# A change to a kernel

A Trainium2 kernel in Tile. Each change is traced through the code before it is run; then its result is given, and at the end why.

## The inputs

From the reference program:

~~~python
D_MODEL = 1024
BATCH = 1
SEQ = 512
DEPTH = 2
MLA_HEADS = 8
MLA_NOPE = 64
MLA_ROPE = 32
MLA_V = 64
MLA_Q_RANK = 768
MLA_KV_RANK = 256
DSA_HEADS = 4
DSA_DIM = 64
IDX_HEADS = 8
IDX_DIM = 32
DSA_TOPK_MAX = 256
RET_HEADS = 4
RET_DK = 64
RET_DV = 64
RET_CHUNK = 128
D_FF = 4 * D_MODEL
ROPE_THETA = 10000.0
EPS = 1e-6
Q_BLOCK = 128
MIX_WIDTH = MLA_HEADS * MLA_V + DSA_HEADS * DSA_DIM + RET_HEADS * RET_DV
MLA_COLS = (MLA_Q_RANK, MLA_KV_RANK, MLA_ROPE)
DSA_COLS = (DSA_HEADS * DSA_DIM, DSA_DIM, DSA_DIM, IDX_HEADS * IDX_DIM, IDX_DIM, IDX_HEADS)
RET_COLS = (RET_HEADS * RET_DK, RET_HEADS * RET_DK, RET_HEADS * RET_DV, RET_HEADS * RET_DV)
SPLITS = MLA_COLS + DSA_COLS + RET_COLS
IN_WIDTH = sum(SPLITS)
kernel_name = 'hymba_mla_dsa_retention_block'
_drawn_inputs = setup_inputs
def setup_inputs(seed: int = 0) -> dict:
    key = jax.random.key(seed)
    ks = jax.random.split(key, 16)
    def nrm(k, shape, scale):
        return jax.random.normal(k, shape, jnp.float32) * scale
    def gain(k, shape):
        return 1.0 + 0.05 * jax.random.normal(k, shape, jnp.float32)
    return {
        'x': nrm(ks[0], (BATCH, SEQ, D_MODEL), 1.0),
        'g_mix': gain(ks[1], (DEPTH, D_MODEL)),
        'w_in': nrm(ks[2], (DEPTH, D_MODEL, IN_WIDTH), D_MODEL ** -0.5),
        'g_q': gain(ks[3], (DEPTH, MLA_Q_RANK)),
        'w_uq': nrm(ks[4], (DEPTH, MLA_Q_RANK, MLA_HEADS * (MLA_NOPE + MLA_ROPE)), MLA_Q_RANK ** -0.5),
        'g_kv': gain(ks[5], (DEPTH, MLA_KV_RANK)),
        'w_ukv': nrm(ks[6], (DEPTH, MLA_KV_RANK, MLA_HEADS * (MLA_NOPE + MLA_V)), MLA_KV_RANK ** -0.5),
        'g_ret': gain(ks[7], (DEPTH, RET_HEADS * RET_DV)),
        'w_out': nrm(ks[8], (DEPTH, MIX_WIDTH, D_MODEL), MIX_WIDTH ** -0.5),
        'g_mlp': gain(ks[9], (DEPTH, D_MODEL)),
        'w_ff1': nrm(ks[10], (DEPTH, D_MODEL, D_FF), D_MODEL ** -0.5),
        'w_ff2': nrm(ks[11], (DEPTH, D_FF, D_MODEL), D_FF ** -0.5),
        'g_final': gain(ks[12], (D_MODEL,)),
    }
def setup_inputs(seed=0):
    import zlib
    import numpy as np
    out = dict(_drawn_inputs(seed))
    spreads = {}
    factors = {'g_q': 8.0, 'g_kv': 3.972, 'g_ret': 2.814}
    for name, (base, spread) in spreads.items():
        noise = np.random.default_rng([zlib.crc32(name.encode()), seed]).standard_normal(out[name].shape)
        drawn = base * np.exp(spread * noise) if base else spread * noise
        out[name] = __import__('jax').numpy.asarray(drawn.astype(out[name].dtype))
    for name, factor in factors.items():
        out[name] = (out[name] * factor).astype(out[name].dtype)
    return out
~~~

## The kernel

This version passes the check below.

~~~python
from collections import deque
import numpy as np
import concourse.bass as bass
import concourse.tile as tile
from concourse import mybir
from concourse._compat import with_exitstack
F32 = mybir.dt.float32
FR = mybir.dt.float32r
BF = mybir.dt.bfloat16
AF = mybir.ActivationFunctionType
ALU = mybir.AluOpType
AX = mybir.AxisListType
P = 128
T = 512
NB = 4
DEPTH = 2
KD = 8
EPS = 1e-6
LAG = 4
TOPN = 6
PEB = 3
GB = 17
PB = 6
HP_W = 100
HP_E = 60
LP_T = 200
FT = 1
WB = 4
TOPK = 128
NEG = -1e30
GONE = -3e38
IDX_SCALE = (8 ** -0.5) * (32 ** -0.5)
A_SCALE = 96 ** -0.5
B_SCALE = 64 ** -0.5
G_MIX, G_MLP, G_Q, G_KV, G_RET, G_LAYER = 0, 8, 16, 22, 24, 26
G_FIN = DEPTH * G_LAYER
T_C64, T_S64, T_C32, T_S32, T_CM, T_SM, T_RQ, T_RK = 0, 1, 2, 3, 4, 5, 6, 10
@with_exitstack
def trunk_kernel(ctx, tc, xT, gains, win, wtk, wuq, wukv, wout, wff1, wff2, tabs, cf, cb, outT):
    nc = tc.nc
    PS = bass.MemoryType.PSUM
    one = ctx.enter_context(tc.tile_pool(name="one", bufs=1))
    sb = ctx.enter_context(tc.tile_pool(name="sb", bufs=1))
    pp = ctx.enter_context(tc.tile_pool(name="pp", bufs=1, space=PS))
    dp = ctx.enter_context(tc.tile_pool(name="dp", bufs=1, space=bass.MemoryType.DRAM))
    xd = [dp.tile([P, T], F32, name=f"xd{k}") for k in range(KD)]
    count = {"n": 0, "w": 0}
    def nm(s):
        count["n"] += 1
        return f"{s}_{count['n']}"
    def S(tag, bufs, shape=None, dt=F32):
        return sb.tile(shape or [P, T], dt, tag=tag, bufs=bufs, name=nm(tag))
    def g_(dt=F32, shape=None):
        return S("g", GB, shape, dt)
    def x_():
        return S("x", 8)
    def u_(dt=FR):
        return S("u", 16, None, dt)
    def qk_():
        return S("qk", 8, [P, 2, T], FR)
    def p_():
        return S("p", PB, [P, 2, T], FR)
    def v_(shape):
        return S("v", 4, shape, FR)
    def tiny(w, tag="tiny", bufs=8, dt=F32):
        return sb.tile([P, w], dt, tag=tag, bufs=bufs, name=nm(tag))
    def mm_ps():
        return pp.tile([P, T], F32, tag="mm", bufs=3, name=nm("mm"))
    def sc_ps():
        return pp.tile([P, T], F32, tag="sc", bufs=3, name=nm("sc"))
    def o_ps():
        return pp.tile([P, T], F32, tag="o", bufs=2, name=nm("o"))
    def R(ap):
        return ap.bitcast(F32)
    def mm(out, lhsT, rhs, start, stop):
        nc.tensor.matmul(out, lhsT, rhs, start=start, stop=stop)
    def mm3(out, ah, al, bh, bl, start, stop):
        mm(out, ah, bh, start, False)
        mm(out, ah, bl, False, False)
        mm(out, al, bh, False, stop)
    nc.scalar.preload_act_table_set("natural_log_exp_and_others")
    gn = one.tile([P, G_FIN + 8], F32, name="gn")
    nc.sync.dma_start(gn, gains)
    x = [x_() for k in range(KD)]
    for k in range(KD):
        nc.sync.dma_start(x[k], xT[k])
    cft = one.tile([P, 640], F32, name="cft")
    nc.sync.dma_start(cft, cf)
    ident, cmq, m01, blk = cft[:, 0:128], cft[:, 128:256], cft[:, 256:512], cft[:, 512:640]
    cbt = one.tile([P, 1024], BF, name="cbt")
    nc.sync.dma_start(cbt, cb)
    id4, cq256, ck256 = cbt[:, 0:512], cbt[:, 512:768], cbt[:, 768:1024]
    idb = cbt[:, 0:128]
    ones = one.tile([P, 1], F32, name="ones")
    nc.gpsimd.memset(ones, 1.0)
    epst = one.tile([P, 1], F32, name="epst")
    nc.gpsimd.memset(epst, EPS)
    def gcol(i):
        return gn[:, i : i + 1]
    mode = {"hi": "a", "lo": "v"}
    def copy_fr(out, src, eng):
        if eng == "a":
            nc.scalar.activation(out, src, AF.Copy)
        elif eng == "p":
            nc.gpsimd.tensor_scalar(out, src, 1.0, 1.0, op0=ALU.mult, op1=ALU.mult)
        else:
            nc.vector.tensor_copy(out, src)
    def wchunk(src, width, parts=2):
        with tc.high_priority(HP_W):
            return wchunk_(src, width, parts)
    def wchunk_(src, width, parts):
        raw = S("wr", 2, [P, 1024])[:, :width]
        nc.sync.dma_start(raw, src)
        res = []
        w = width // parts
        for c in range(parts):
            hi, lo = S("wh", WB, None, FR)[:, :w], S("wl", WB, None, FR)[:, :w]
            rc = raw[:, c * w : (c + 1) * w]
            n = count["w"]
            count["w"] += 1
            copy_fr(hi, rc, mode["hi"][n % len(mode["hi"])])
            if mode["lo"][n % len(mode["lo"])] == "v":
                nc.vector.tensor_sub(lo, rc, R(hi))
            else:
                nc.gpsimd.tensor_sub(lo, rc, R(hi))
            res.append((hi, lo))
        return res
    def gemm(wsrc, kk, acts):
        kk = list(kk)
        parts = 2 if len(kk) > 2 else 1
        ch = wchunk(wsrc, len(kk) * P, parts)
        out = mm_ps()
        per = len(kk) // parts
        for j, k in enumerate(kk):
            ah, al = acts[k]
            h, l = ch[j // per]
            js = slice(j % per * P, j % per * P + P)
            mm3(out, h[:, js], l[:, js], ah, al, j == 0, j == len(kk) - 1)
        return out
    def split(src, hi, lo, eng="a"):
        copy_fr(hi, src, eng)
        nc.vector.tensor_sub(lo, src, R(hi))
    def rsqrt4(v, w):
        l = tiny(w)
        nc.scalar.activation(l, v, AF.Ln)
        y = tiny(w)
        nc.scalar.activation(y, l, AF.Exp, scale=-0.5)
        a = tiny(w)
        nc.vector.tensor_mul(a, y, y)
        nc.vector.tensor_mul(a, a, v)
        nc.vector.tensor_scalar(a, a, -0.5, 1.5, op0=ALU.mult, op1=ALU.add)
        nc.vector.tensor_mul(y, y, a)
        return y
    def stats(ss, dim, r2=None):
        ps = sc_ps()
        for b in range(NB):
            mm(ps[:, b : b + 1], ss[:, b * P : (b + 1) * P], ones, True, True)
        v = tiny(4)
        if r2 is None:
            nc.vector.tensor_scalar(v, ps[:, :4], 1.0 / dim, EPS, op0=ALU.mult, op1=ALU.add)
        else:
            nc.vector.scalar_tensor_tensor(v, ps[:, :4], 1.0 / dim, r2, op0=ALU.mult, op1=ALU.mult)
            nc.vector.tensor_scalar(v, v, EPS, None, op0=ALU.add)
        return rsqrt4(v, 4)
    def bcast(y, out):
        ps = sc_ps()
        for b in range(NB):
            nc.tensor.transpose(ps[:, b * P : (b + 1) * P], y[:, b : b + 1].to_broadcast([P, P]), ident)
        nc.scalar.activation(out, ps, AF.Copy)
    def sumsq_add(ss, src, first):
        if first:
            nc.scalar.activation(ss, src, AF.Square)
        else:
            s = g_()
            nc.scalar.activation(s, src, AF.Square)
            nc.gpsimd.tensor_add(ss, ss, s)
    def make_u(xk, gc):
        uh, ul = u_(), u_()
        nc.scalar.activation(uh, xk, AF.Copy, scale=gc)
        nc.vector.scalar_tensor_tensor(ul, xk, gc, R(uh), op0=ALU.mult, op1=ALU.subtract)
        return uh, ul
    def table(i):
        t = g_()
        nc.sync.dma_start(t, tabs[i])
        return t
    def rope(z, ct, st, swaps):
        zs = g_()
        for dst, src in swaps:
            nc.sync.dma_start(zs[dst], z[src])
        nc.gpsimd.tensor_mul(z, z, ct)
        nc.gpsimd.tensor_mul(zs, zs, st)
        nc.vector.tensor_add(z, z, zs)
        return z
    half = [(slice(0, 64), slice(64, 128)), (slice(64, 128), slice(0, 64))]
    odd = [(slice(0, P, 2), slice(1, P, 2)), (slice(1, P, 2), slice(0, P, 2))]
    mixed = []
    for r0, w in ((0, 32), (64, 16), (96, 16)):
        mixed.append((slice(r0, r0 + w), slice(r0 + w, r0 + 2 * w)))
        mixed.append((slice(r0 + w, r0 + 2 * w), slice(r0, r0 + w)))
    k8 = list(range(8))
    ss = S("ss", 1)
    for k in range(KD):
        if k == 0:
            nc.scalar.activation(ss, x[0], AF.Square)
        else:
            s = g_()
            nc.scalar.activation(s, x[k], AF.Square)
            nc.vector.tensor_add(ss, ss, s)
    pend = deque()
    pvs = {}
    def push(f):
        pend.append(f)
        while len(pend) > LAG:
            pend.popleft()()
    def flush():
        while pend:
            pend.popleft()()
    def pv_step(i, ph, pl, vh, vl, done):
        q0 = P * min(i, 2)
        if i == 0:
            pvs["o"], pvs["l"], pvs["h"] = o_ps(), vl, ph
        o = pvs["o"]
        mm(o[:, q0:], vh, ph, i == 0, False)
        mm(o[:, q0:], vh, pl, False, False)
        if i > 0:
            mm(o[:, q0:], vl, ph, False, False)
        if i == NB - 1:
            mm(o, pvs["l"], pvs["h"], False, True)
            done(o)
    def recip(y, s):
        nc.scalar.activation(y, s, AF.Ln)
        nc.scalar.activation(y, y, AF.Exp, scale=-1.0)
        nc.gpsimd.tensor_mul(s, s, y)
    xsrc = xT
    for l in range(DEPTH):
        G0 = l * G_LAYER
        mode.update(hi="a", lo="vvp")
        u = [make_u(x[k], gcol(G0 + G_MIX + k)) for k in range(KD)]
        rtok = tiny(4, "rtok", 2)
        y = stats(ss, 1024)
        nc.vector.tensor_copy(rtok, y)
        rb = g_()
        bcast(rtok, rb)
        def win_tile(n):
            return gemm(win[l, n], k8, u)
        def scaled(ps):
            z = g_()
            with tc.high_priority(HP_E):
                nc.vector.tensor_mul(z, ps, rb)
            return z
        z = scaled(win_tile(0))
        z = rope(z, table(T_CM), table(T_SM), mixed)
        kmh, kml = S("km", 2, None, FR), S("km", 2, None, FR)
        split(z, kmh, kml)
        kst = g_(FR, [96, T])
        nc.sync.dma_start(R(kst[0:32]), R(kmh[96:128]))
        nc.sync.dma_start(R(kst[32:64]), R(kmh[96:128]))
        nc.sync.dma_start(R(kst[64:96]), R(kml[96:128]))
        nc.gpsimd.memset(R(kmh[96:97]), -1.0)
        ct, st = table(T_C32), table(T_S32)
        qst = []
        for t in range(2):
            z = rope(scaled(win_tile(1 + t)), ct, st, half)
            qh, ql = g_(FR), g_(FR)
            split(z, qh, ql)
            s = v_([96, 4, 384])
            nc.sync.dma_start(R(s[0:32]), R(qh[:, P:]))
            nc.sync.dma_start(R(s[32:64]), R(ql[:, P:]))
            nc.sync.dma_start(R(s[64:96]), R(qh[:, P:]))
            qst.append(s)
        vth, vtl = v_([P, NB, 384]), v_([P, NB, 384])
        nc.gpsimd.memset(R(vth[:, :, 0:64]), 1.0)
        nc.gpsimd.memset(R(vtl[:, :, 0:64]), 0.0)
        wtok = tiny(32, "wtok", 1)
        tps = [mm_ps(), mm_ps(), o_ps(), o_ps()]
        for c in range(3):
            nk = min(3, KD - 3 * c)
            for j, (h_, l_) in enumerate(wchunk(wtk[l, c][:, : nk * 328], nk * 328, nk)):
                k = 3 * c + j
                ah, al = u[k]
                for b in range(NB):
                    bs = slice(b * P, (b + 1) * P)
                    mm3(tps[b][:, :328], ah[:, bs], al[:, bs], h_, l_, k == 0, k == KD - 1)
        for b in range(NB):
            o = tps[b]
            z = g_()
            with tc.high_priority(HP_E):
                nc.scalar.activation(z[:, :328], o[:, :328], AF.Copy, scale=rtok[:, b : b + 1])
            nc.vector.tensor_scalar(wtok[:, b * 8 : b * 8 + 8], z[:, 320:328], IDX_SCALE, None, op0=ALU.mult)
            mu = tiny(4)
            zv = z[:, 64:320].rearrange("p (h d) -> p h d", h=4)
            nc.vector.tensor_reduce(mu, zv, axis=AX.X, op=ALU.add)
            nc.vector.tensor_scalar(mu, mu, 1.0 / 64, None, op0=ALU.mult)
            nc.vector.tensor_sub(zv, zv, mu.rearrange("p (h o) -> p h o", o=1).to_broadcast([P, 4, 64]))
            split(z[:, :320], vth[:, b, 64:384], vtl[:, b, 64:384])
        mix = [(None, None)] * 8
        fill_top, fill_ret = deque(), deque()
        maskadd = [cq256, None, None, None]
        accs = [None]
        for j in range(1, NB):
            n = P * (j + 1)
            acc = g_()[:, :n]
            for h in range(8):
                ps = sc_ps()[:, :n]
                mm(ps, qst[h // 4][:, h % 4, (j - 1) * P : j * P], kst[:, :n], True, True)
                r = g_()[:, :n]
                nc.scalar.activation(r, ps, AF.Relu)
                wcol = wtok[:, j * 8 + h : j * 8 + h + 1]
                if h == 0:
                    nc.vector.tensor_scalar(acc, r, wcol, None, op0=ALU.mult)
                else:
                    nc.vector.scalar_tensor_tensor(acc, r, wcol, acc, op0=ALU.mult, op1=ALU.add)
            nc.vector.tensor_add(acc[:, j * P :], acc[:, j * P :], cmq)
            accs.append(acc)
        def top_round(j):
            with tc.high_priority(-LP_T):
                m8 = tiny(8, "m8", 6)
                nc.vector.max(m8, accs[j])
                nc.vector.match_replace(out=accs[j], in_to_replace=m8, in_values=accs[j], imm_value=GONE)
        def top_mask(j):
            ma = S(f"ma{j}", 1, [P, P * (j + 1)], BF)
            nc.vector.tensor_scalar(ma, accs[j], -2e38, NEG, op0=ALU.is_gt, op1=ALU.mult)
            maskadd[j] = ma
        for _ in range(TOPK // 8):
            for j in range(1, NB):
                fill_top.append((top_round, j))
        for j in range(1, NB):
            fill_top.append((top_mask, j))
        def filler(n_top, n_ret):
            for q, n in ((fill_top, n_top), (fill_ret, n_ret)):
                for _ in range(n):
                    if q:
                        f, *a = q.popleft()
                        f(*a)
        rqk = []
        sgs = [None, None]
        rts = [None, None]
        def rq_tile(pr, base, tb):
            z = rope(scaled(win_tile(base + pr)), table(tb + 2 * pr), table(tb + 2 * pr + 1), odd)
            a = qk_()
            split(z, a[:, 0], a[:, 1])
            rqk.append(a)
        def ret_score(pr, e, i):
            rq, rk = rqk[2 * pr], rqk[2 * pr + 1]
            rows = slice(64 * e, 64 * e + 64)
            q0 = P * min(i, 2)
            n = T - q0
            ps = sc_ps()[:, :n]
            ks = slice(i * P, (i + 1) * P)
            mm3(ps, rk[rows, 0, ks], rk[rows, 1, ks], rq[rows, 0, q0:], rq[rows, 1, q0:], True, True)
            pt = p_()[:, :, :n]
            ph, pl = pt[:, 0], pt[:, 1]
            split(ps, ph, pl)
            w = P if i < 3 else 2 * P
            mb = m01[:, 2 * P - w :].rearrange("p (o n) -> p o n", o=1).to_broadcast([P, 2, w])
            nc.gpsimd.tensor_mul(pt[:, :, :w], R(pt[:, :, :w]), mb)
            cs = slice(128 + P * pr, 256 + P * pr)
            push(lambda: pv_step(i, ph, pl, vth[:, i, cs], vtl[:, i, cs], lambda o: ret_done(pr, e, o)))
        def ret_done(pr, e, o):
            rows = slice(64 * e, 64 * e + 64)
            if e == 0:
                rts[pr] = g_()
            rt = rts[pr]
            nc.scalar.activation(rt[rows], o[rows], AF.Copy)
            if e == 0:
                return
            sg = sgs[pr]
            sq = g_()
            nc.scalar.activation(sq, rt, AF.Square)
            ps = sc_ps()
            mm(ps, blk, sq, True, True)
            yv = g_()
            nc.scalar.activation(yv, ps, AF.Ln, bias=epst)
            nc.scalar.activation(yv, yv, AF.Exp, scale=-0.5)
            nc.gpsimd.tensor_mul(sq, yv, yv)
            nc.vector.scalar_tensor_tensor(sq, ps, EPS, sq, op0=ALU.add, op1=ALU.mult)
            nc.gpsimd.tensor_scalar(sq, sq, -0.5, 1.5, op0=ALU.mult, op1=ALU.add)
            nc.gpsimd.tensor_mul(yv, yv, sq)
            nc.vector.scalar_tensor_tensor(rt, rt, gcol(G0 + G_RET + pr), yv, op0=ALU.mult, op1=ALU.mult)
            nc.gpsimd.tensor_mul(rt, rt, sg)
            mh, ml = g_(FR), g_(FR)
            split(rt, mh, ml)
            mix[6 + pr] = (mh, ml)
        dq = []
        def aq_tile(t):
            a = (qk_(), qk_())
            dq.append(a)
            nc.gpsimd.memset(R(a[0][64:96]), 0.0)
            z = rope(scaled(win_tile(9 + t)), table(T_C64), table(T_S64), half)
            qh, ql = g_(FR), g_(FR)
            split(z, qh, ql)
            nc.sync.dma_start(R(a[0][0:64]), R(qh))
            nc.sync.dma_start(R(a[1][0:64]), R(ql))
        def rg_tile(pr):
            sg = scaled(win_tile(7 + pr))
            e = g_()
            nc.vector.tensor_scalar(e, sg, -80.0, -1.0, op0=ALU.max, op1=ALU.mult)
            nc.scalar.activation(e, e, AF.Exp)
            nc.gpsimd.tensor_scalar(e, e, 1.0, 1.0, op0=ALU.mult, op1=ALU.add)
            nc.vector.reciprocal(e, e)
            nc.gpsimd.tensor_mul(sg, sg, e)
            sgs[pr] = sg
        class LowRank:
            def __init__(self, n0, cnt, gc, dim):
                self.n0, self.cnt, self.gc, self.dim = n0, cnt, gc, dim
                self.raws = []
                self.s2 = None
            def tile(self, t):
                if t == 0:
                    self.s2 = S("ss", 1)
                ps = win_tile(self.n0 + t)
                z = x_()
                nc.scalar.activation(z, ps, AF.Copy)
                sumsq_add(self.s2, z, t == 0)
                self.raws.append(z)
            def factor(self):
                r2 = tiny(4)
                nc.vector.tensor_mul(r2, rtok, rtok)
                y = stats(self.s2, self.dim, r2)
                f = tiny(4)
                nc.vector.tensor_mul(f, y, rtok)
                self.fb = g_()
                bcast(f, self.fb)
            def convert(self):
                res = []
                for t in range(self.cnt):
                    z = self.raws[t]
                    nc.vector.scalar_tensor_tensor(z, z, gcol(self.gc + t), self.fb, op0=ALU.mult, op1=ALU.mult)
                    h_, l_ = u_(), u_()
                    split(z, h_, l_, "a")
                    res.append((h_, l_))
                return res
        rq_tile(0, 3, T_RQ)
        filler(FT, 0)
        rq_tile(0, 5, T_RK)
        filler(FT, 0)
        for e in range(2):
            for i in range(NB):
                fill_ret.append((ret_score, 0, e, i))
        rq_tile(1, 3, T_RQ)
        filler(FT, 1)
        rq_tile(1, 5, T_RK)
        filler(FT, 1)
        for e in range(2):
            for i in range(NB):
                fill_ret.append((ret_score, 1, e, i))
        for t in range(2):
            rg_tile(t)
            filler(FT, 1)
        for t in range(2):
            aq_tile(t)
            filler(FT, 1)
        kv = LowRank(11, 2, G0 + G_KV, 256)
        for t in range(2):
            kv.tile(t)
            filler(FT, 1)
        kv.factor()
        cq = LowRank(13, 6, G0 + G_Q, 768)
        for t in range(6):
            cq.tile(t)
            filler(FT, 1)
        filler(0, 16)
        flush()
        cq.factor()
        kvn = kv.convert()
        uq = cq.convert()
        aug = [96, 32]
        rrow = [slice(64, 96), slice(0, 32)]
        krows = [slice(0, 97), slice(0, 128)]
        prow = [slice(0, 96), slice(0, 128)]
        mk = [(qk_(), qk_()) for _ in range(2)]
        mq = {}
        for e in range(2):
            if e:
                nc.gpsimd.memset(R(mk[e][0][32:64]), 0.0)
                nc.gpsimd.memset(R(mk[e][1][32:64]), 0.0)
            nc.gpsimd.memset(R(mk[e][0][aug[e] : aug[e] + 1]), -1.0)
            for i, km in enumerate((kmh, kml)):
                for pr in range(2):
                    nc.sync.dma_start(R(mk[e][i][rrow[e], pr]), R(km[64:96]))
        vv = []
        wk = []
        def round_head(rd):
            vh, vl = v_([P, NB, 2, 192]), v_([P, NB, 2, 192])
            for pr in range(2):
                nc.gpsimd.memset(R(vh[:, :, pr, 64:128]), 1.0)
                nc.gpsimd.memset(R(vl[:, :, pr, 64:128]), 0.0)
            vv.append((vh, vl))
            z = g_()
            ps = gemm(wuq[l, 4 + rd], range(6), uq)
            nc.scalar.activation(z, ps, AF.Copy)
            z = rope(z, table(T_C32), table(T_S32), half)
            rh, rl = g_(FR), g_(FR)
            split(z, rh, rl)
            wk.append((rh, rl))
            ((wkh, wkl),) = wchunk(wukv[l, rd][:, 512:], 512, 1)
            for b in range(NB):
                ps = mm_ps()[:, :256]
                for k in range(2):
                    ah, al = kvn[k]
                    vs = slice(k * 256, 256 + k * 256)
                    mm3(ps, ah[:, b * P : (b + 1) * P], al[:, b * P : (b + 1) * P], wkh[:, vs], wkl[:, vs],
                        k == 0, k == 1)
                dsth = vh[:, b].rearrange("p r (e d) -> p r e d", e=3)[:, :, 0:3:2]
                dstl = vl[:, b].rearrange("p r (e d) -> p r e d", e=3)[:, :, 0:3:2]
                src = ps.rearrange("p (r e d) -> p r e d", r=2, e=2)
                nc.scalar.activation(dsth, src, AF.Copy)
                nc.vector.tensor_sub(dstl, src, R(dsth))
        def pair_q(gp):
            rd, pr = divmod(gp, 2)
            psq = gemm(wuq[l, gp], range(6), uq)
            psk = gemm(wukv[l, rd][:, pr * 256 : pr * 256 + 256], range(2), kvn)
            for e in range(2):
                mq[gp, e] = q = (S("x", 8, None, FR), S("x", 8, None, FR))
                for i in range(2):
                    if e:
                        nc.gpsimd.memset(R(q[i][32:64]), 0.0)
                    nc.sync.dma_start(R(q[i][rrow[e]]), R(wk[rd][i][2 * pr + e : 128 : 4]))
            mtp = tiny(8)
            for e in range(2):
                rows = slice(64 * e, 64 * e + 64)
                q = mq[gp, e]
                split(psq[rows], q[0][rows], q[1][rows])
                split(psk[rows], mk[e][0][rows, pr], mk[e][1][rows, pr])
                kr = prow[e]
                ps = sc_ps()
                for j in range(2):
                    o = ps[:, 256 * j : 256 * j + 256]
                    mm(o, q[0][kr, j * P : (j + 1) * P], mk[e][0][kr, pr, :256], True, False)
                    if j == 0:
                        mm(o, idb, cq256, False, True)
                    else:
                        mm(o[:, P:], idb, cq256[:, :P], False, True)
                nc.vector.tensor_reduce(mtp[:, 4 * e : 4 * e + 2],
                                        ps.rearrange("p (j k) -> p j k", j=2), axis=AX.X, op=ALU.max)
                for j in (2, 3):
                    n = P * (j + 1)
                    ps = sc_ps()[:, :n]
                    mm(ps, q[0][kr, j * P : (j + 1) * P], mk[e][0][kr, pr, :n], True, False)
                    mm(ps[:, j * P :], idb, cq256[:, :P], False, True)
                    nc.vector.tensor_reduce(mtp[:, 4 * e + j : 4 * e + j + 1], ps, axis=AX.X, op=ALU.max)
            ps = sc_ps()
            nc.tensor.transpose(ps[0:8, 0:P], mtp, ident)
            mr = sb.tile([16, P], FR, tag="mr", bufs=2, name=nm("mr"))
            nc.scalar.activation(mr[0:8], ps[0:8, 0:P], AF.Copy)
            for e in range(2):
                nc.sync.dma_start(R(mq[gp, e][0][aug[e] : aug[e] + 1]), R(mr[4 * e : 4 * e + 4]))
        oss = {}
        def pair_done(gp, e, o):
            s = oss[gp] if e else g_()
            oss[gp] = s
            nc.scalar.activation(s[64 * e : 64 * e + 64], o[64 - 64 * e : 128 - 64 * e], AF.Copy)
            oss[gp, e] = o
            if e == 0:
                return
            y = g_()
            recip(y, s)
            for e in range(2):
                rows = slice(64 * e, 64 * e + 64)
                nc.vector.tensor_mul(y[rows], oss[gp, e][rows], y[rows])
            nc.vector.scalar_tensor_tensor(s, s, 2.0, y, op0=ALU.subtract, op1=ALU.mult)
            mt_ = qk_()
            mh, ml = mt_[:, 0], mt_[:, 1]
            nc.scalar.activation(mh, s, AF.Copy, scale=-1.0)
            nc.vector.scalar_tensor_tensor(ml, s, -1.0, R(mh), op0=ALU.mult, op1=ALU.subtract)
            mix[gp] = (mh, ml)
        def pair_attn(gp):
            rd, pr = divmod(gp, 2)
            vh, vl = vv[rd]
            for e in range(2):
                qh, ql = mq[gp, e]
                kh, kl = mk[e][0][:, pr], mk[e][1][:, pr]
                kr, k1 = krows[e], prow[e]
                cs = slice(64 * e, 64 * e + 128)
                for i in range(NB):
                    q0 = P * min(i, 2)
                    n = T - q0
                    ks = slice(i * P, (i + 1) * P)
                    ps = sc_ps()[:, :n]
                    mm(ps, kh[kr, ks], qh[kr, q0:], True, False)
                    mm(ps, kh[k1, ks], ql[k1, q0:], False, False)
                    if i < 3:
                        mm(ps[:, :P], idb, ck256[:, P:], False, False)
                    else:
                        mm(ps, idb, ck256, False, False)
                    mm(ps, kl[k1, ks], qh[k1, q0:], False, True)
                    pe = S("pe", PEB)[:, :n]
                    nc.scalar.activation(pe, ps, AF.Exp, scale=A_SCALE)
                    pt = p_()[:, :, :n]
                    ph, pl = pt[:, 0], pt[:, 1]
                    split(pe, ph, pl, "p")
                    push(lambda i=i, ph=ph, pl=pl, e=e, cs=cs: pv_step(
                        i, ph, pl, vh[:, i, pr, cs], vl[:, i, pr, cs], lambda o: pair_done(gp, e, o)))
        def dsa_max():
            mt = tiny(16, "mt", 2)
            mtv = mt.rearrange("p (h j) -> p j h", j=NB)
            for j in range(NB):
                n = max(2, j + 1) * P
                per = T // n
                for h0 in range(0, 4, per):
                    ps = sc_ps()
                    for h in range(h0, h0 + per):
                        o = ps[:, (h - h0) * n : (h - h0 + 1) * n]
                        mm(o, dq[h // 2][0][0:64, h % 2, j * P : (j + 1) * P], kmh[0:64, :n], True, False)
                        mm(o, idb, maskadd[j][:, :n], False, True)
                    nc.vector.tensor_reduce(mtv[:, j, h0 : h0 + per],
                                            ps[:, : per * n].rearrange("p (h k) -> p h k", h=per),
                                            axis=AX.X, op=ALU.max)
            ps = sc_ps()
            nc.tensor.transpose(ps[0:16, 0:P], mt, ident)
            mr = sb.tile([16, P], FR, tag="mr", bufs=2, name=nm("mr"))
            nc.scalar.activation(mr, ps[0:16, 0:P], AF.Copy)
            for t in range(2):
                nc.sync.dma_start(R(dq[t][0][96:97]), R(mr[8 * t : 8 * t + 8]))
        def dsa_all():
            for t in (4, 5):
                mix[t] = (g_(FR), g_(FR))
            dsa_o = [None]
            def dsa_pv(j, i, ph, pl):
                if i == 0:
                    dsa_o[0] = o_ps()
                o = dsa_o[0]
                mm3(o, vth[:, i, 0:128], vtl[:, i, 0:128], ph, pl, i == 0, i == j)
                if i < j:
                    return
                js = slice(j * P, (j + 1) * P)
                hs = slice(64, 128)
                s, y, oh = g_(), g_(), g_()
                nc.scalar.activation(s[hs], o[0:64], AF.Copy)
                recip(y[hs], s[hs])
                nc.vector.tensor_mul(y[hs], o[hs], y[hs])
                nc.vector.scalar_tensor_tensor(s[hs], s[hs], 2.0, y[hs], op0=ALU.subtract, op1=ALU.mult)
                oh = oh.bitcast(FR)
                nc.scalar.activation(oh[hs], s[hs], AF.Copy, scale=-1.0)
                s4 = s[hs].rearrange("p (t e n) -> p t e n", t=2, e=2)
                h4 = oh[hs].rearrange("p (t e n) -> p t e n", t=2, e=2)
                for h in range(4):
                    rows = slice(64 * (h % 2), 64 * (h % 2) + 64)
                    nc.scalar.activation(mix[4 + h // 2][0][rows, js], s4[:, h // 2, h % 2], AF.Copy, scale=-1.0)
                    nc.vector.scalar_tensor_tensor(mix[4 + h // 2][1][rows, js], s4[:, h // 2, h % 2], -1.0,
                                                   R(h4[:, h // 2, h % 2]), op0=ALU.mult, op1=ALU.subtract)
            def dsa_score(j, i):
                js = slice(j * P, (j + 1) * P)
                ps = sc_ps()
                ks = slice(i * P, (i + 1) * P)
                for t in range(2):
                    pt = ps[:, t * 256 : t * 256 + 256]
                    mm(pt, kmh[0:97, ks], dq[t][0][0:97, :, js], True, False)
                    mm(pt, kmh[0:64, ks], dq[t][1][0:64, :, js], False, False)
                    mm(pt, maskadd[j][:, ks], id4[:, :256], False, False)
                    mm(pt, kml[0:64, ks], dq[t][0][0:64, :, js], False, True)
                pe = S("pe", PEB)
                nc.scalar.activation(pe, ps, AF.Exp, scale=B_SCALE)
                pp_ = p_()
                ph, pl = pp_[:, 0], pp_[:, 1]
                split(pe, ph, pl, "p")
                push(lambda: dsa_pv(j, i, ph, pl))
            for j in range(NB):
                for i in range(j + 1):
                    dsa_score(j, i)
        round_head(0)
        pair_q(0)
        pair_q(1)
        filler(TOPN, 0)
        pair_attn(0)
        filler(60, 0)
        dsa_max()
        pair_attn(1)
        dsa_all()
        round_head(1)
        pair_q(2)
        pair_q(3)
        pair_attn(2)
        pair_attn(3)
        flush()
        ss = S("ss", 1)
        x = [x_() for _ in range(KD)]
        for n in range(KD):
            nc.sync.dma_start(x[n], xsrc[n])
        for n in range(KD):
            ps = gemm(wout[l, n], (6, 7, 4, 5, 0, 1, 2, 3), mix)
            nc.vector.tensor_add(x[n], x[n], ps)
            sumsq_add(ss, x[n], n == 0)
        mode.update(hi="ap", lo="v")
        u = [make_u(x[k], gcol(G0 + G_MLP + k)) for k in range(KD)]
        y = stats(ss, 1024)
        y2 = tiny(4)
        nc.vector.tensor_mul(y2, y, y)
        r2b = g_()
        bcast(y2, r2b)
        ss = S("ss", 1)
        for c in range(4):
            act = []
            for f in range(8):
                ps = gemm(wff1[l, c * 8 + f], k8, u)
                r = g_()
                nc.scalar.activation(r, ps, AF.Relu)
                a = qk_()
                nc.scalar.activation(a[:, 0], r, AF.Square)
                nc.gpsimd.tensor_mul(r, r, r)
                nc.vector.tensor_sub(a[:, 1], r, R(a[:, 0]))
                act.append((a[:, 0], a[:, 1]))
            for n in range(KD):
                ps = gemm(wff2[l, c, n], k8, act)
                t = g_()
                nc.vector.tensor_mul(t, ps, r2b)
                if c < 3:
                    nc.gpsimd.tensor_add(x[n], x[n], t)
                else:
                    nc.vector.tensor_add(x[n], x[n], t)
                    if l + 1 < DEPTH:
                        nc.sync.dma_start(xd[n], x[n])
                    sumsq_add(ss, x[n], n == 0)
        xsrc = xd
    y = stats(ss, 1024)
    rbf = g_()
    bcast(y, rbf)
    for k in range(KD):
        t = g_()
        nc.vector.scalar_tensor_tensor(t, x[k], gcol(G_FIN + k), rbf, op0=ALU.mult, op1=ALU.mult)
        nc.sync.dma_start(outT[k], t)
def _constants():
    import ml_dtypes
    def cs(d):
        inv = (10000.0 ** (-np.arange(0, d, 2) / d)).astype(np.float32)
        ang = (np.arange(T, dtype=np.float32)[:, None] * inv[None, :]).astype(np.float64)
        return np.cos(ang).T, np.sin(ang).T
    def block(d, h):
        c, s = (np.repeat(t, h, 0) for t in cs(d))
        return np.concatenate([c, c]), np.concatenate([-s, s])
    def pairs(d):
        c, s = (np.repeat(t, 2, 0) for t in cs(d))
        s = s.copy()
        s[0::2] *= -1
        return c, s
    lg = np.log1p(-np.exp2(-5.0 - np.arange(4, dtype=np.float32)), dtype=np.float32).astype(np.float64)
    pos = np.arange(T, dtype=np.float64)
    tabs = [*block(64, 2), *block(32, 4)]
    for one, two in zip(block(64, 1), block(32, 1)):
        tabs.append(np.concatenate([one, two, two]))
    c64, s64 = pairs(64)
    for sign, scale in ((1.0, 1.0), (-1.0, 64.0 ** -0.5)):
        for pr in range(2):
            dec = [np.exp(sign * pos * lg[2 * pr + e]) * scale for e in range(2)]
            tabs.append(np.concatenate([c64 * dec[0], c64 * dec[1]]))
            tabs.append(np.concatenate([s64 * dec[0], s64 * dec[1]]))
    tabs = np.stack(tabs).astype(np.float32)
    i = np.arange(P)
    ident = np.eye(P)
    cmq = np.where(i[None, :] <= i[:, None], 0.0, NEG)
    c01 = (i[:, None] <= i[None, :]).astype(np.float64)
    m01 = np.concatenate([np.zeros((P, P)), c01], 1)
    blk = np.kron(np.eye(2), np.full((64, 64), 1.0 / 64))
    cf = np.concatenate([ident, cmq, m01, blk], 1).astype(np.float32)
    ckk = np.where(i[:, None] <= i[None, :], 0.0, NEG)
    full = np.full((P, P), NEG)
    cb = np.concatenate([np.tile(ident, (1, 4)), cmq, full, full, ckk], 1).astype(ml_dtypes.bfloat16)
    return tabs, cf, cb
def _pack(w):
    K, N = w.shape
    return w.reshape(K // P, P, N // P, P).transpose(2, 1, 0, 3).reshape(N // P, P, K)
def _heads(cols, d, h):
    return cols.reshape(-1, h, 2, d // 2).transpose(0, 2, 3, 1).reshape(-1)
def _interleave(cols, d):
    return cols.reshape(-1, 2, d // 2).transpose(0, 2, 1).reshape(-1)
def _layout(inputs):
    f = {k: np.ascontiguousarray(np.asarray(v)) for k, v in inputs.items()}
    o = np.cumsum([0, 768, 256, 32, 256, 64, 64, 256, 32, 8, 256, 256, 256, 256])
    cq, ckv, kr, aq, ak, av, qi, ki, wi, rq, rk, rv, rg = [np.arange(o[i], o[i + 1]) for i in range(13)]
    perm = np.concatenate([ak, kr, ki, _heads(qi, 32, 4), _interleave(rq, 64), _interleave(rk, 64), rg,
                           _heads(aq, 64, 2), ckv, cq])
    tperm = np.concatenate([av, rv, wi])
    uqc = np.arange(768).reshape(8, 96)
    uqperm = np.concatenate([uqc[:, :64].reshape(-1), _heads(uqc[:, 64:].reshape(-1), 32, 4)])
    ukc = np.arange(1024).reshape(8, 128)
    kcols, vcols = ukc[:, :64].reshape(-1), ukc[:, 64:].reshape(-1)
    d = {}
    d["xT"] = np.ascontiguousarray(f["x"][0].T).reshape(KD, P, T)
    gs = []
    for l in range(DEPTH):
        for n in ("g_mix", "g_mlp", "g_q", "g_kv", "g_ret"):
            gs.append(f[n][l].reshape(-1, P).T)
    gs.append(f["g_final"].reshape(-1, P).T)
    d["gains"] = np.concatenate(gs, 1)
    L = range(DEPTH)
    d["win"] = np.stack([_pack(f["w_in"][l][:, perm]) for l in L])
    wtk = np.zeros((DEPTH, 9, P, 328), np.float32)
    for l in L:
        wtk[l, :8] = f["w_in"][l][:, tperm].reshape(KD, P, 328)
    d["wtk"] = wtk.reshape(DEPTH, 3, 3, P, 328).transpose(0, 1, 3, 2, 4).reshape(DEPTH, 3, P, 984)
    d["wuq"] = np.stack([_pack(f["w_uq"][l][:, uqperm]) for l in L])
    wk = np.stack([_pack(f["w_ukv"][l][:, kcols]) for l in L]).reshape(DEPTH, 2, 2, P, 256)
    wk = wk.transpose(0, 1, 3, 2, 4).reshape(DEPTH, 2, P, 512)
    wv = np.stack([f["w_ukv"][l][:, vcols].reshape(2, P, 2, 256).transpose(2, 1, 0, 3).reshape(2, P, 512)
                   for l in L])
    d["wukv"] = np.concatenate([wk, wv], 3)
    mo = np.concatenate([np.arange(t * P, (t + 1) * P) for t in (6, 7, 4, 5, 0, 1, 2, 3)])
    d["wout"] = np.stack([_pack(f["w_out"][l][mo]) for l in L])
    d["wff1"] = np.stack([_pack(f["w_ff1"][l]) for l in L])
    d["wff2"] = np.stack([np.stack([_pack(f["w_ff2"][l][c * 1024 : (c + 1) * 1024]) for c in range(4)])
                          for l in L])
    d["tabs"], d["cf"], d["cb"] = _constants()
    return {k: np.ascontiguousarray(v) for k, v in d.items()}
def kernel(**inputs):
    import concourse.bacc as _bacc
    from concourse.bass_utils import run_bass_kernel_spmd as _run
    d = _layout(inputs)
    nc = _bacc.Bacc("TRN2", target_bir_lowering=False, num_devices=1)
    args = {k: nc.dram_tensor("in_" + k, v.shape, mybir.dt.from_np(v.dtype), kind="ExternalInput").ap()
            for k, v in d.items()}
    args["outT"] = nc.dram_tensor("out_t", (KD, P, T), F32, kind="ExternalOutput").ap()
    with tile.TileContext(nc) as tc:
        trunk_kernel(tc, **args)
    r = _run(nc, [{"in_" + k: v for k, v in d.items()}], core_ids=[0])
    return np.ascontiguousarray(r.results[0]["out_t"].reshape(KD * P, T).T).reshape(1, T, KD * P)
~~~

## The check

Each version is built for the chip and then run in the instruction-level simulator with its race detector on. The run must end, and the outputs must be finite and agree with the reference within bounds. A version can fail by a data race, a semaphore race, a deadlock, NaN or inf, wrong values, a read of memory that it has not written, or a refusal by the build. The simulator fills memory that was never written with NaN and refuses most reads of bytes that still belong to an earlier tile. Tile gives a tile its slot at its first write; tiles of one tag take their slots in the order in which the code first writes them, while other ready work may be reordered; a deadlock over slots is found when the kernel is built. The race detector takes semaphore waits and drains, with what follows from them, as order. Queue order serves between TensorE's matmuls and transposes, except in the row-tile case below; on another engine it does not order a compute instruction's write after an earlier compute instruction's read, whatever the distance. It also counts as data races, when nothing orders them, two engines on one PSUM bank and 32-partition quadrant, reads included; two matmuls from different row tiles of one tiling mode into one bank and quadrant; and two Pool instructions in which different Q7 cores both read or both write the same 16 partitions, the cores being counted from each operand's start partition. A wait on an engine's compute instruction covers its earlier compute instructions. Most reads of SBUF or PSUM bytes last written under another tensor's name are refused, padding included.

## Change 1, to the kernel above

~~~diff
--- before.py
+++ after.py
@@ -378,7 +378,7 @@
             nc.gpsimd.tensor_mul(yv, yv, sq)
             nc.vector.scalar_tensor_tensor(rt, rt, gcol(G0 + G_RET + pr), yv, op0=ALU.mult, op1=ALU.mult)
             nc.gpsimd.tensor_mul(rt, rt, sg)
-            mh, ml = g_(FR), g_(FR)
+            mh, ml = u_(), u_()
             split(rt, mh, ml)
             mix[6 + pr] = (mh, ml)
         dq = []
@@ -421,12 +421,12 @@
                 nc.vector.tensor_mul(f, y, rtok)
                 self.fb = g_()
                 bcast(f, self.fb)
-            def convert(self):
+            def convert(self, alloc):
                 res = []
                 for t in range(self.cnt):
                     z = self.raws[t]
                     nc.vector.scalar_tensor_tensor(z, z, gcol(self.gc + t), self.fb, op0=ALU.mult, op1=ALU.mult)
-                    h_, l_ = u_(), u_()
+                    h_, l_ = alloc(FR), alloc(FR)
                     split(z, h_, l_, "a")
                     res.append((h_, l_))
                 return res
@@ -459,11 +459,10 @@
         for t in range(6):
             cq.tile(t)
             filler(FT, 1)
-        filler(0, 16)
-        flush()
+            if t == 0:
+                kvn = kv.convert(g_)
         cq.factor()
-        kvn = kv.convert()
-        uq = cq.convert()
+        uq = cq.convert(u_)
         aug = [96, 32]
         rrow = [slice(64, 96), slice(0, 32)]
         krows = [slice(0, 97), slice(0, 128)]
@@ -480,19 +479,12 @@
                     nc.sync.dma_start(R(mk[e][i][rrow[e], pr]), R(km[64:96]))
         vv = []
         wk = []
-        def round_head(rd):
+        def round_v(rd):
             vh, vl = v_([P, NB, 2, 192]), v_([P, NB, 2, 192])
             for pr in range(2):
                 nc.gpsimd.memset(R(vh[:, :, pr, 64:128]), 1.0)
                 nc.gpsimd.memset(R(vl[:, :, pr, 64:128]), 0.0)
             vv.append((vh, vl))
-            z = g_()
-            ps = gemm(wuq[l, 4 + rd], range(6), uq)
-            nc.scalar.activation(z, ps, AF.Copy)
-            z = rope(z, table(T_C32), table(T_S32), half)
-            rh, rl = g_(FR), g_(FR)
-            split(z, rh, rl)
-            wk.append((rh, rl))
             ((wkh, wkl),) = wchunk(wukv[l, rd][:, 512:], 512, 1)
             for b in range(NB):
                 ps = mm_ps()[:, :256]
@@ -506,10 +498,23 @@
                 src = ps.rearrange("p (r e d) -> p r e d", r=2, e=2)
                 nc.scalar.activation(dsth, src, AF.Copy)
                 nc.vector.tensor_sub(dstl, src, R(dsth))
+        def round_rope(rd):
+            z = g_()
+            ps = gemm(wuq[l, 4 + rd], range(6), uq)
+            nc.scalar.activation(z, ps, AF.Copy)
+            z = rope(z, table(T_C32), table(T_S32), half)
+            rh, rl = g_(FR), g_(FR)
+            split(z, rh, rl)
+            wk.append((rh, rl))
+        def pair_k(gp):
+            rd, pr = divmod(gp, 2)
+            psk = gemm(wukv[l, rd][:, pr * 256 : pr * 256 + 256], range(2), kvn)
+            for e in range(2):
+                rows = slice(64 * e, 64 * e + 64)
+                split(psk[rows], mk[e][0][rows, pr], mk[e][1][rows, pr])
         def pair_q(gp):
             rd, pr = divmod(gp, 2)
             psq = gemm(wuq[l, gp], range(6), uq)
-            psk = gemm(wukv[l, rd][:, pr * 256 : pr * 256 + 256], range(2), kvn)
             for e in range(2):
                 mq[gp, e] = q = (S("x", 8, None, FR), S("x", 8, None, FR))
                 for i in range(2):
@@ -521,7 +526,6 @@
                 rows = slice(64 * e, 64 * e + 64)
                 q = mq[gp, e]
                 split(psq[rows], q[0][rows], q[1][rows])
-                split(psk[rows], mk[e][0][rows, pr], mk[e][1][rows, pr])
                 kr = prow[e]
                 ps = sc_ps()
                 for j in range(2):
@@ -658,17 +662,25 @@
             for j in range(NB):
                 for i in range(j + 1):
                     dsa_score(j, i)
-        round_head(0)
+        round_v(0)
+        pair_k(0)
+        filler(0, 16)
+        flush()
+        round_rope(0)
         pair_q(0)
+        pair_k(1)
         pair_q(1)
         filler(TOPN, 0)
         pair_attn(0)
         filler(60, 0)
         dsa_max()
+        pair_k(2)
+        round_rope(1)
+        pair_q(2)
         pair_attn(1)
         dsa_all()
-        round_head(1)
-        pair_q(2)
+        round_v(1)
+        pair_k(3)
         pair_q(3)
         pair_attn(2)
         pair_attn(3)
@@ -809,7 +821,7 @@
     args = {k: nc.dram_tensor("in_" + k, v.shape, mybir.dt.from_np(v.dtype), kind="ExternalInput").ap()
             for k, v in d.items()}
     args["outT"] = nc.dram_tensor("out_t", (KD, P, T), F32, kind="ExternalOutput").ap()
-    with tile.TileContext(nc) as tc:
+    with tile.TileContext(nc, schedule_with_timeline_sim=True) as tc:
         trunk_kernel(tc, **args)
     r = _run(nc, [{"in_" + k: v for k, v in d.items()}], core_ids=[0])
     return np.ascontiguousarray(r.results[0]["out_t"].reshape(KD * P, T).T).reshape(1, T, KD * P)
~~~

### Trace

1. Hunks in order.
 - `ret_done`: `mh, ml` move from tag `g` (17 slots) to tag `u` (16).
 - `LowRank.convert` takes `alloc`; `h_, l_` come from it.
 - cq loop: at t == 0 `kvn = kv.convert(g_)`; `filler(0, 16)` and `flush()` leave this place; `uq = cq.convert(u_)`.
 - `round_head` splits into `round_v` (tags `v`, `wr/wh/wl`, `mm`) and `round_rope` (`g`, `wr/wh/wl`, `mm`).
 - `pair_k` takes the `psk` gemm and the `mk` split out of `pair_q`.
 - New order of calls: `round_v(0)`, `pair_k(0)`, ret drain, `round_rope(0)`, and so on. `pair_k(2)`, `round_rope(1)` and `pair_q(2)` go ahead of `pair_attn(1)`.
 - `TileContext(nc, schedule_with_timeline_sim=True)`.

2. Tag `u`. `make_u` fills all 16 slots, and the last reader is `win_tile(18)` in cq.tile(5). Ret scores are emitted one per filler: 2 in the rq tiles, 2 in rg, 2 in aq, 2 in kv, 6 in cq, making 14; two remain. With LAG = 4, push 12 (cq t = 3) runs pv 8, thus `ret_done(0,1)`, whose `mh` wants a `u` slot before cq.tile(4) and (5) have read `u`. Is that a cycle? cq.tile(4) and (5) need `mm`, `wh/wl`, `x` and a `g` for the square; none waits on `mh`. The held tile is `rt` in `g`. Other ready work may pass `mh`, so the reads finish and the slots come free.

3. Order of first writes in `u`: mh0, ml0, twelve of `uq`, mh1, ml1, which is exactly 16. `uq` waits on `cq.fb`, built from `ss` and a `sc` bank; mh1 waits on ret pv 16, which needs no `u`. After wout, `make_u` for the MLP has 12 slots from `uq` (last read in `pair_q(3)`) and 4 from mix[6], mix[7] once the wout gemms end. No cycle is left.

4. `kvn` before its reads: `kv.factor()` precedes the cq loop and sets `self.fb`. At cq t = 0 `convert` scales both raws and splits into four `g` tiles; `g_(FR)` gives [P, T] float32r, as `u_` did. `round_v(0)` and `pair_k(0)` come later. The bytes are written by ACT and DVE under the same names that are read.

5. Tag `g` at that point: accs 3, rb 1, sg 2, rt0 1, kv.fb 1, kvn 4 = 12 of 17, and rb, fb and sg[0] leave soon. Around `round_rope(0)`: accs 3, kvn 4, rt1, sg1, sq, yv, then z, two tables, zs, rh, rl. The full sum is 16 (17 with cq.fb), and most are transient, with releases that do not depend on later `g` tiles.

6. Tag `qk` with the drain moved. rqk takes 4, dq 4; then `mk` wants 4. rqk[0:2] is last read by score 8 at kv.tile(1), so mk[0] gets those. mk[1] needs rqk[2:4], last read by scores 15 and 16, which now stand after the `mk` memsets and after `pair_k(0)`. Could the scores be stuck behind mk[1]? `pair_k(0)` holds one `mm` bank until mk[1] is written. Scores 15 and 16 use `sc`, `p`, `m01` and `rqk`; their pv uses `o`, `vth`, `vtl`. None of these belongs to mk[1] or to `mm`. The `sc` banks written ahead of them in code are those of `cq.factor`, which need only cq tiles. `p` holds 6, with at most 5 pending. So the scores issue, rqk releases and mk[1] is written.

7. `qk` later: `mt_ = qk_()` in `pair_done` finds mk 4 + dq 4 occupied, and waits until the last `dsa_score` releases dq. Meanwhile oss[0] and oss[1] stay in `g`. Does the heavier `g` now block dsa? Held: kvn 4, wk round-1 pair 2, mix[4], mix[5] 4, oss 2 = 12. `dsa_pv` takes s, y, oh: 15 ≤ 17. accs are gone, since the dsa matmuls read `maskadd`, made after them. s, y and oh release within one j, so the ten scores finish; dq then gives four slots to mt0 to mt3.

8. Tag `x`: kv 2 + cq 6 fill 8. `pair_q(0)` and `pair_q(1)` each take 4. `pair_q(2)` takes the 4 of mq[0], whose readers in `pair_attn(0)` already stand before it. `pair_q(3)` takes those of mq[1], after `pair_attn(1)`. Closed.

9. Values in `mk`. `pair_k(2)` has rd 1, pr 0 and writes `mk[e][*][rows, 0]` after `pair_attn(0)` read pr 0. `pair_attn(1)` comes after it but reads only `[:, 1]`, written by `pair_k(1)`. `pair_k(3)` overwrites pr 1 after `pair_attn(1)`. Each `pair_q(gp)` follows its `pair_k(gp)`; the aug and rope rows are not touched by the split rows. The values hold.

10. `wk` and `vv` indexing: `round_rope(0)` then (1) append wk[0], wk[1]; `pair_q(2)` uses wk[1], already present. `round_v(1)` appends vv[1] before `pair_attn(2)`. Tag `v`: at `round_v(1)` the pv of `pair_attn(1)` has been popped by dsa's ten pushes, so vv[0]'s two slots are free while four dsa pv still hold vth, vtl. That fits 4 slots.

11. Pending queue: the lambdas capture per-call `gp`, `pr`, `vh`. `flush()` after the ret scores empties `pend` before `pair_attn(0)`. Two `o` banks serve as before. Fill counts: top items 51 (48 + 3); 16 + 6 + 60 calls cover them before `dsa_max`.

12. Engine rules: no new matmul shape, operand partition or Pool start partition appears. For these rules a move from `g` to `u` changes only which slot is used, and both tags are [P, 512] × 4 bytes. The Trainium skill's PSUM collision rule (two engines on one bank and quadrant) meets no new sharing inside one tile; psk in `pair_k` is read by ACT then DVE, the DVE op depending on the ACT output. No pool grows, so space is unchanged.

13. `schedule_with_timeline_sim=True`: its definition is not printed; it changes the scheduling order, and dependencies are still drawn by Tile. What remains is that a different order might reach a slot deadlock, but steps 2, 6 and 7 find no cycle of resources.

14. Weighing. No certain fault was found. The riskiest new access is the write of mk[1] ahead of ret scores 15 and 16, closed by `ret_score` using nothing that belongs to mk[1] or to `mm`. Second is mh0 in `u`, closed by cq.tile(4) and (5) needing nothing it holds. The forecast is that it passes, with a build-time deadlock as the chief residual risk.

Verdict before the run: it passes the check (chance of passing: 77 in 100).

### Result

The version passed the check.

## Why change 1 passed

A near version deadlocked:

~~~text
DeadlockException: Deadlock detected!
Tile v_560_2291 (needed by I-2293, InstMemset from kernel.py::485) is waiting for a slot of tag 'v' of pool 'sb' (bufs=4); all of that tag's slots are held by v_406_1692, v_407_1693, v_78_347, v_79_348.
Tile wr_686_2858 (needed by I-2859, InstDMACopy from kernel.py::113) is waiting for a slot of tag 'wr' of pool 'sb' (bufs=2); all of that tag's slots are held by wr_614_2520, wr_682_2841.
Tile wh_615_2522 (needed by I-2524, InstActivation from kernel.py::103) is waiting for a slot of tag 'wh' of pool 'sb' (bufs=4); all of that tag's slots are held by wh_563_2299, wh_570_2341, wh_575_2359, wh_577_2363.
[cut]
~~~

From that version to this one:

~~~diff
--- before.py
+++ after.py
@@ -675,10 +675,10 @@
         filler(60, 0)
         dsa_max()
-        round_v(1)
         pair_k(2)
         round_rope(1)
+        pair_q(2)
         pair_attn(1)
-        pair_q(2)
         dsa_all()
+        round_v(1)
         pair_k(3)
         pair_q(3)
~~~

The place most easily broken is tag `v` (four slots): `vth` and `vtl`, read up to the last pv step that `dsa_all` pushes, and the vh, vl of `round_v(0)`, read by the pv steps of `pair_attn(1)`. `round_v(1)` needs two of them.

Here it stands after `dsa_all()`, whose ten pushes pop the last four pv steps of `pair_attn(1)`. Two slots come free with no help from `round_v(1)`.

The near version calls it before `pair_k(2)`. Its message shows `v_560_2291` waiting on `v_406`, `v_407`, `v_78`, `v_79`. By the name counter, 406/407 are `vv[0]` and 78/79 `vth`, `vtl`.

The rest is likely, as the message is cut. The three `mm` banks fill with `round_v(1)` products that cannot be copied out, so its `wh_563` stays held. `round_rope(1)` then gets no bank for its `z`. Tiles of one tag are first written in code order, so the later `y = g_()` in `pair_done(0, 1)` waits behind `z`. Both `o` banks stay held, and the pv steps that would free `vv[0]` never run.

The code-order rule comes from the check's text, the holders from the message. What the move of `pair_q(2)` adds alone is not run.

On a chip. No chip run of this version is shown, and a pass in the simulator leaves that open.

The trace in hindsight. Step 10 decided it: with `round_v(1)` after `dsa_all`, `vv[0]` is already popped and four `v` slots suffice. Step 14 ranked the mk[1] write first instead.

One step is false. Step 5 says "The full sum is 16 (17 with cq.fb)". Its list is accs 3, kvn 4, rt 1, sg 1, sq, yv, z, two tables, zs, rh, rl: 17, and 18 with cq.fb, above the 17 slots. That is no failure: `rope` finishes with the tables and `zs` before `split` writes `rh`, so they are not all live together.

Step 13 rested on the unprinted meaning of `schedule_with_timeline_sim=True`. The pass settles the doubts of steps 2, 6 and 7 about slot cycles for this build.

To carry over. When a call that allocates from a full tag is moved earlier, list the last reader of each held slot, and check that none of them stands behind the moved call through another tag's code-order first writes.
